# A change to a kernel

A Trainium2 kernel in raw Bass. Each change is traced through the code before it is run; then its result is given, and at the end why.

## The inputs

From the reference program:

~~~python
D_MODEL = 1024
BATCH = 1
SEQ = 256
DEPTH = 2
DEC_BATCH = 8
DEC_SEQ = 1
PAST_LEN = 2048
PAGE_SIZE = 128
S5_WIDTH = D_MODEL // 2
S5_GROUP = 16
S5_GROUPS = S5_WIDTH // S5_GROUP
S5_STATE = 64
GDN_HEAD_DIM = 128
GDN_WIDTH = D_MODEL // 2
GDN_HEADS = GDN_WIDTH // GDN_HEAD_DIM
GDN_CONV = 4
GDN_CHUNK = 64
QKV_WIDTH = 3 * GDN_WIDTH
D_FF = (7 * D_MODEL) // 2
N_EXPERTS = 8
TOP_K = 2
N_DENSE = (DEPTH + 1) // 2
N_MOE = DEPTH // 2
N_MOD = 6
NORM_EPS = 1e-6
L2_EPS = 1e-6
IN_SIZES = (S5_WIDTH, QKV_WIDTH, GDN_WIDTH, GDN_HEADS, GDN_HEADS, D_MODEL, D_MODEL)
IN_COLS = S5_WIDTH + QKV_WIDTH + GDN_WIDTH + 2 * GDN_HEADS + 2 * D_MODEL
kernel_name = 'hybrid_s5_gdn_adaln_moe_step'
~~~

The reference program's inputs, by name, type and shape:

~~~text
x_prompt: float32 [1, 256, 1024]
x_sample: float32 [8, 1, 1024]
c_prompt: float32 [1, 1024]
c_sample: float32 [8, 1024]
state_s5_re: float32 [2, 8, 32, 64]
state_s5_im: float32 [2, 8, 32, 64]
state_gdn: float32 [2, 8, 4, 128, 128]
state_conv: float32 [2, 8, 3, 1536]
g_mix: float32 [2, 1024]
g_ffn: float32 [2, 1024]
g_final: float32 [1024]
w_ada: float32 [2, 1024, 6144]
b_ada: float32 [2, 6144]
w_in: float32 [2, 1024, 4616]
s5_lambda_re: float32 [2, 32, 64]
s5_lambda_im: float32 [2, 32, 64]
s5_log_dt: float32 [2, 32]
s5_b_re: float32 [2, 32, 64, 16]
s5_b_im: float32 [2, 32, 64, 16]
s5_c_re: float32 [2, 32, 16, 64]
s5_c_im: float32 [2, 32, 16, 64]
s5_d: float32 [2, 512]
w_s5_glu: float32 [2, 512, 2048]
gdn_conv_w: float32 [2, 4, 1536]
gdn_a_log: float32 [2, 4]
gdn_dt_bias: float32 [2, 4]
gdn_norm_w: float32 [2, 128]
w_gdn_out: float32 [2, 512, 1024]
w_out: float32 [2, 1024, 1024]
w_ffn_gate_up: float32 [1, 1024, 7168]
w_ffn_down: float32 [1, 3584, 1024]
w_router: float32 [1, 1024, 8]
b_router: float32 [1, 8]
w_exp_gate_up: float32 [1, 8, 1024, 7168]
w_exp_down: float32 [1, 8, 3584, 1024]
~~~

## The kernel

This version passes the check below. Parts that the changes do not touch are left out, as marked.

~~~python
import math
from contextlib import ExitStack
import numpy as np
import concourse.bass as bass
from concourse import mybir
ALU = mybir.AluOpType
ACT = mybir.ActivationFunctionType
AX = mybir.AxisListType
F32 = mybir.dt.float32
F32R = mybir.dt.float32r
I32 = mybir.dt.int32
P = 128
# ... lines 13 to 16 left out
KD = D // P
# ... lines 18 to 28 left out
FF = 7 * D // 2
FT = FF // P
NE = 8
# ... lines 32 to 34 left out
SLOT = 8
# ... lines 36 to 52 left out
UP_S, DOWN_S = 2 * FT * KD // SLOT, FT * KD // SLOT
FFN_S = UP_S + DOWN_S
# ... lines 55 to 58 left out
NCH = FT // 4
# ... lines 60 to 64 left out
for _n, _w in (("g_mix", KD), ("g_ffn", KD), ("b_ada", ADA_T), ("s5_d", UT), ("conv_w", TAPS * QT), ("gdn_w", 1),
               ("lam_re", JT), ("lam_im", JT), ("log_dt", JT), ("a_log", NH), ("dt_bias", NH), ("g_final", KD),
               ("b_router", NE), ("quad", 4)):
# ... lines 68 to 72 left out
def trunk_program(nc, x_in, c_in, cols_in, masks_in, iota_in, sel_in, bpk_in, cpk_in, bt_in, s5s_in, gdn_in, conv_in,
                  wab_in, wr_in, w_in, y_out, s5_out, gdnp_out, gdns_out, conv_out):
    with ExitStack() as ctx:
        def sb(name, shape, dt=F32):
            return ctx.enter_context(nc.sbuf_tensor(name, shape, dt))
        sems = {}
        def sem(name):
            if name not in sems:
                sems[name] = ctx.enter_context(nc.semaphore(name))
            return sems[name]
# ... lines 83 to 87 left out
        arena = sb("arena", [P, 2 * FT * N])
# ... lines 89 to 95 left out
        selw = sb("selw", [P, NE, NE])
# ... lines 97 to 104 left out
        wr = sb("wr", [P, KD, NE])
# ... lines 106 to 123 left out
        rt = sb("rt", [P, 3, NE])
        rtx = sb("rtx", [P, 12, NE])
        pick = sb("pick", [P, 2, 3, NE + 2])
        cnt = sb("cnt", [1, 1], I32)
        ywt = sb("ywt", [P, 1])
        bank = [ctx.enter_context(nc.psum_tensor(f"bank{b}", [P, 512], F32)) for b in range(8)]
# ... lines 130 to 169 left out
        ahi, alo = over("ahi", [P, FT, N], arena_at, 0), over("alo", [P, FT, N], arena_at, FT * N)
# ... lines 171 to 184 left out
        acc = cv[:, 0:KD, :]
        QUAD = 4 * CAP
        ea = ar(2 * B1, NCH, TT * P)
        at_e = 2 * B1 + NCH * TT * P
        erow = ar(at_e, 3, TT, P)
        srow = ar(at_e + 3 * TT * P, 2, TT, P)
        ys = ar(at_e + 5 * TT * P, D)
        ring2 = over("ring2", [P, ERING - RING, SLOT * P], where(whi), 0, F32)
        yh = over("yh", [P, D], arena_at, at_e + 6 * CH)
        yl = over("yl", [P, D], slab_at, QT * (3 + N) + KD * N + 4)
        dcT = over("dcT", [P, N], arena_at, at_e + 6 * CH + D)
        dsel = over("dsel", [P, 3, QUAD], arena_at, at_e + 6 * CH + D + N)
        dw = ar(at_e + 6 * CH + D + N + 3 * QUAD, 3, CAP)
        iota = ar(at_e + 6 * CH + D + N + 3 * QUAD + 3 * CAP, PASSES * CAP)
        gx = ar(at_e + 6 * CH + D + N + 3 * QUAD + 3 * CAP + PASSES * CAP, KD, QUAD)
        def col(l, name, i=0, w=None):
            at, width = COLS[name]
            return cols[:, l, at + i:at + i + (width - i if w is None else w)]
        full = [sem(f"full{b}") for b in range(8)]
        free = [sem(f"free{b}") for b in range(8)]
        group, order, reads = {}, [], [0] * 8
        ROT = 7
        def open_bank(pe, name, readers=1):
            b = len(order) % ROT
            if reads[b]:
                pe.wait_ge(free[b], reads[b])
            reads[b] += readers
            group[name] = (b, len(order) // ROT + 1, reads[b])
            order.append(name)
            return bank[b]
        def filled(eng, name):
            b, n, _ = group[name]
            eng.wait_ge(full[b], n)
            return bank[b]
        def gives(ins, name):
            ins.then_inc(free[group[name][0]], 1)
        def one_left(eng, name):
            b, _, n = group[name]
            eng.wait_ge(free[b], n - 1)
        def taken(eng, name):
            b, _, n = group[name]
            eng.wait_ge(free[b], n)
        landed = [sem(f"landed{r}") for r in range(RING)]
        landed2 = [sem(f"landed2_{r}") for r in range(ERING - RING)]
        used = sem("slots_used")
        class Stream:
            pos, blk, owed = 0, 0, False
        stream = Stream()
        def weights(pe):
            r = stream.pos % RING
            if stream.blk == 0:
                pe.wait_ge(landed[r], 16 * (stream.pos // RING + 1))
            b = stream.blk
            stream.blk += 1
            if stream.blk == SLOT:
                stream.pos, stream.blk = stream.pos + 1, 0
            return ring[:, r, b * P:(b + 1) * P]
        def mm(pe, out, rhs, start, stop):
            first = stream.blk == 0
            w = weights(pe)
            ins = pe.matmul(out, w, rhs, start=start, stop=stop)
            if first and stream.owed:
                ins.then_inc(used, 1)
            if first:
                stream.owed = True
            return ins
        count = {}
        def then(eng, ins, name):
            count[name] = count.get(name, 0) + 1
            ins.then_inc(sem(name), 1)
            eng.wait_ge(sem(name), count[name])
        def takes(eng, ins, name):
            gives(ins, name)
            b, _, n = group[name]
            eng.wait_ge(free[b], n)
        LOADS = ("x", "c", "cols", "masks", "iota", "route", "states")
        for b in range(8):
            sem(f"full{b}")
        ld = {n: sem(f"in_{n}") for n in LOADS}
        block = ctx.enter_context(nc.Block())
# ... lines 265 to 278 stand in the diff
        def up_bank(c, r):
            return bank[TT * (c % 2) + r]
        def down_bank(r):
            return bank[TT + r]
        def quarter(j, r):
            return (j, r) if j < TT else (r, TT)
        def rounds_of(eng, body):
            body.begin(0, 0, None)
            for e in range(NE):
                body(e, e - 1, e // 4, e, e % 4, None)
            body.finish(NE - 1)
            eng.wait_ge(sem("cnt_done"), 1)
            most = eng.value_load(cnt[0:1, 0:1])
            with eng.If(most > CAP):
                with eng.Fori(1, PASSES) as a:
                    body.begin(a * (NE + 1) - 1, a * NP, a)
                    with eng.Fori(0, NP) as i:
                        for s in range(4):
                            body(a * NE + i * 4 + s, a * (NE + 1) - 1 + i * 4 + s, a * NP + i, i * 4 + s, s, a)
                    body.end(a * (NE + 1) - 1 + NE, a)
                body.spilled()
        ADAS = [(0, 0)] + ADA_IN[0] + [ADA_LATE[0]] + ADA_IN[1] + [ADA_LATE[1]]
        def chunk_after(m):
            return [c for c in range(NCH) if m == KD * (c + 1)]
        def place(m):
            p = m % ERING
            return ring[:, (MIX1_END + p) % RING, :] if p < RING else ring2[:, p - RING, :]
        def place_sem(m):
            p = m % ERING
            return landed[(MIX1_END + p) % RING] if p < RING else landed2[p - RING]
        def place_count(q, m):
            p = m % ERING
            before = len([n for n in range(MIX1_END) if n % RING == (MIX1_END + p) % RING]) if p < RING else 0
            return q * (16 * FFN_S // ERING) + 16 * (before + m // ERING + 1)
        Y_AFTER = [7, 11, 15]
        def unit_at(l, u):
            at, k = (FFN0_END if l else ADA_S) + UT + S5_STEPS + ADA_S * len(ADA_IN[l]), 0
            for step, n in UNITS.items():
                k += n
                if u < k:
                    return at + u
                at += LATE.get(step, 0)
        def glu_at(l, i):
            return out_at(l, 0) - GLU_S + i
        def out_at(l, i):
            return (MIX1_END if l else MIX0_END) - OUT_S + i
        def units(step):
            steps = list(UNITS)
            at = sum(UNITS[s] for s in steps[:steps.index(step)])
            return range(at, at + UNITS[step])
        def ada_ends(l):
            n = len(ADA_IN[l])
            return [2 * -(-ADA_S * (i + 1) // (2 * n)) - 1 for i in range(n)]
        def count_rms(tag):
            return {("mix", 0): 1, ("ffn", 0): 2, ("mix", 1): 3, ("ffn", 1): 4, ("end", 0): 5}[tag]
        @block.tensor
        def _(pe):
            def rms(tag):
                if tag == ("mix", 0):
                    pe.wait_ge(sem("ones_done"), 1)
                ps = open_bank(pe, ("rms",) + tag)
                for k in range(KD):
                    pe.wait_ge(sem("sq_done"), KD * (count_rms(tag) - 1) + k + 1)
                    ins = pe.matmul(ps[:, 0:N], ones[:, :], xsq[:, k, :], start=k == 0, stop=k == KD - 1)
                    if tag == ("ffn", 0) and k == 0:
                        ins.then_inc(sem("spl_used"), SPL - 1)
                ins.then_inc(full[group[("rms",) + tag][0]], 1)
                if tag in WARM:
                    name = ("warm",) + tag
                    ps = open_bank(pe, name, 0)
                    for i in range(WARM[tag]):
                        ins = pe.matmul(ps[:, 0:N], ones[:, :], xT[:, i % KD, :], start=True, stop=True)
                    close(ins, name)
            def close(ins, name):
                ins.then_inc(full[group[name][0]], 1)
            def project(name, rhs, kt, readers=1):
                ps = open_bank(pe, name, readers)
                for k in range(kt):
                    ins = mm(pe, ps[:, 0:N], rhs(k), k == 0, k == kt - 1)
                close(ins, name)
# ... lines 359 to 414 left out
            def ada_slots(n):
                for _ in range(n):
# ... lines 417 to 420 left out
                    for jj in range(2):
# ... lines 422 to 424 left out
                        ins = pe.matmul(bank[7][32 * j:32 * j + 32, :], cT[:, at // 2, :],
# ... lines 426 to 441 left out
            def mixer(l):
# ... lines 443 to 511 left out
                def fill(step):
                    for u in units(step):
                        unit(u)
                    if step != "y":
                        ada_slots(LATE.get(step, 0))
# ... lines 517 to 773 left out
            def dense():
                drained()
                BODY = 4 * RING
                with pe.Fori(0, UP_S // BODY) as it:
                    for s in range(BODY):
                        f, half = s // 2, s % 2
                        pe.wait_ge(sem("lo_done"), it * BODY + (s + 1))
                        if half == 0:
                            pe.wait_ge(sem("act_done"), it * (BODY // 2) + f if f >= 2 else it * (BODY // 2 - 1 + f) + 1)
                        for k in range(KD):
                            if s == 0:
                                pe.wait_ge(sem("hl_done"), k + 2)
                            ins = split_product(bank[2 * (f % 2) + half][:, 0:N],
                                                lambda t: t[:, s % SPL, k * P:(k + 1) * P], hh[:, k, :], hl[:, k, :],
                                                k == 0, k == KD - 1, k == 0)
                        if half:
                            ins.then_inc(sem("up_full"), 1)
                for m in range(KD):
                    if m >= 2:
                        pe.wait_ge(sem("down_taken"), m - 1)
                    for k in range(FT):
                        b = m * FT + k
                        s, i = UP_S + b // SLOT, b % SLOT
                        if i == 0:
                            pe.wait_ge(sem("lo_done"), s + 1)
                        if m == 0 and k % 2 == 0:
                            pe.wait_ge(sem("al_done"), k + 2)
                        ins = split_product(bank[4 + m % 2][:, 0:N], lambda t: t[:, s % SPL, i * P:(i + 1) * P],
                                            ahi[:, k, :], alo[:, k, :], k == 0, k == FT - 1, i == 0)
                    ins.then_inc(sem("down_full"), 1)
                pe.wait_ge(sem("down_taken"), KD)
                stream.pos += FFN_S
            def experts_setup():
                pe.wait_ge(ld["route"], 32)
                pe.wait_ge(sem("h_smp"), 4)
                ps = [open_bank(pe, ("rl", g)) for g in range(3)]
                for k in range(KD):
                    pe.wait_ge(sem("h_act"), 2 * KD + k + 1)
                    for g in range(3):
                        m = P if g < 2 else NB
                        ins = narrow(ps[g][0:m, 0:NE], hT[:, k, P * g:P * g + m], wr[:, k, :], k == 0, k == KD - 1)
                        if k == KD - 1:
                            close(ins, ("rl", g))
                for g in range(3):
                    m = P if g < 2 else NB
                    for half in range(2):
                        name = ("ht", g, half)
                        ps = open_bank(pe, name, 2)
                        for k in range(4):
                            ins = pe.transpose(ps[0:m, k * P:(k + 1) * P], hT[:, 4 * half + k, P * g:P * g + m], ident)
                        close(ins, name)
                pe.wait_ge(sem("sel_done"), 1)
                ps = open_bank(pe, ("rank",))
                for g in range(4):
                    m = P if g != 2 else NB
                    o = ps[0:m, 8 * g:8 * g + 8]
                    for a in range(min(g, 3)):
                        ka = P if a < 2 else NB
                        ins = pe.matmul(o, ones[0:ka, 0:m], rt[0:ka, a, :], start=a == 0, stop=g == 3 and a == 2)
                    if g < 3:
                        ins = pe.matmul(o, upper[0:m, 0:m], rt[0:m, g, :], start=g == 0, stop=True)
                close(ins, ("rank",))
                drained()
            class Experts:
                def gather(self, m, pg, banks):
                    if m == 0:
                        pe.wait_ge(sem("dsel_done"), pg * 1 + 1)
                    if m >= 5:
                        pe.wait_ge(sem("gx_done"), pg * KD + (m - 4))
                    for t in range(3):
                        for src in (hth, htl):
                            ins = pe.matmul(bank[banks[m]][:, 0:QUAD], src[:, t, m * P:(m + 1) * P], dsel[:, t, :],
                                            start=t == 0 and src is hth, stop=t == 2 and src is htl)
                    ins.then_inc(sem("gather_full"), 1)
                def combine(self, m, g, b):
                    if m == 0:
                        pe.wait_ge(sem("ye_done"), g * 2 + 2)
                    pe.matmul(b[:, 0:N], yh[:, m * P:(m + 1) * P], dcT[:, :], start=True, stop=False)
                    pe.matmul(b[:, 0:N], yl[:, m * P:(m + 1) * P], dcT[:, :],
                              start=False, stop=True).then_inc(sem("down_full"), 1)
                def begin(self, g, pg, a):
                    if a is None:
                        for m in range(KD):
                            self.gather(m, pg, FIRST_BANK)
                def end(self, g, a):
                    for m in range(KD):
                        pe.wait_ge(sem("down_taken"), g * KD + (KD + m - 1))
# ... lines 861 to 866 stand in the diff
                                pe.wait_ge(sem("ye_done"), g * 2 + m // 4 + 1)
                            if t:
                                if m == KD - 1:
                                    pe.wait_ge(sem("x_ffn"), KD + 1)
                                o = bank[LAST[m]][:, 0:SEQ]
                            else:
                                o = bank[4][:, NB * m:NB * m + NB]
                            for i, part in enumerate((yh, yl)):
                                ins = pe.matmul(o, part[:, m * P:(m + 1) * P], dcT[:, n0:n1], start=i == 0, stop=i == 1)
                            if t:
                                ins.then_inc(sem("down_full"), 1)
                        if t == 0:
                            ins.then_inc(sem("smp_full"), 1)
                def spilled(self):
                    pass
                def __call__(self, q, g, pg, e, sub, a):
                    expert(self, q, g, pg, e, sub, a)
            def expert(self, q, g, pg, e, sub, a):
                returns = a is not None or q > 0
                ahead = a is None and sub == 3 and e < NE - 1
                def slot_products(s, x, first, last):
                    w = place(s)
                    for r in range(TT):
                        for j in range(4):
                            t, c = quarter(j, r)
                            o = up_bank(s // KD, r) if s < UP_S else down_bank(r)
                            ins = pe.matmul(o[32 * j:32 * j + 32, 0:DQ], x(t), w[:, DQ * c:DQ * c + DQ],
                                            start=first, stop=last)
                    ins.then_inc(sem("e_used"), 1)
                def turn(c):
                    pe.wait_ge(sem("act_done"), q * NCH + (FT + 1 + c + 1))
                    for r in range(TT):
# ... lines 899 to 921 stand in the diff
                    for m in range(KD):
                        self.gather(m, pg, GATHER_BANK)
                    pe.wait_ge(sem("gx_done"), pg * KD + KD)
                mine = CAP * sub
                for s in range(UP_S):
                    c, k = s // KD, s % KD
# ... lines 928 to 942 stand in the diff
                    s, c, i = UP_S + f, f // 4, f % 4
                    pe.wait_ge(place_sem(s), place_count(q, s))
                    if f == 0:
                        pe.wait_ge(sem("act_done"), q * NCH + (FT + 1 + NCH - 1))
                    if i == 0:
                        pe.wait_ge(sem("turned_done"), q * NCH + (c + 1))
                    at = lambda t: P * i + 32 * t if i < TT else P * t + CAP
                    slot_products(s, lambda t: ea[:, c, at(t):at(t) + 32], f == 0, f == FT - 1)
                    between(s)
            mixer(0)
            rms(("ffn", 0))
            dense()
            mixer(1)
            rms(("ffn", 1))
            experts_setup()
            rounds_of(pe, Experts())
            for k in range(KD):
                pe.wait_ge(sem("sq_done"), KD * (count_rms(("end", 0)) - 1) + k + 1)
                ins = pe.matmul(bank[4][:, 0:N], ones[:, :], xsq[:, k, :], start=k == 0, stop=k == KD - 1)
            ins.then_inc(sem("end_full"), 1)
        @block.sync
        def _(sp):
            def segment(n0, n1, before, gone, each):
                def load(n, at=None):
                    sp.dma_start(ring[:, n % RING, :], w_in[n if at is None else at]).then_inc(landed[n % RING], 16)
                for n in range(n0, n0 + RING):
                    before(n - RING)
                    load(n)
                whole = (n1 - n0 - RING) // RING
                with sp.Fori(0, whole) as i:
                    for r in range(RING):
                        sp.wait_ge(sem(gone), i * RING + (each + r + 1))
                        load(n0 + RING + r, i * RING + (n0 + RING + r))
                for n in range(n0 + RING * (whole + 1), n1):
                    sp.wait_ge(sem(gone), each + n - n0 - RING + 1)
                    load(n)
            def mixer_slot(l, n0, n1):
                def wait(n):
                    if n == n1 - 1:
                        filled(sp, ("wo", l, KD - 1))
                    else:
                        sp.wait_ge(used, (MIX0_END - 1) * l + n - n0 + 1)
                return wait
            first = ADA_S + RING
            for n in range(first):
                if n >= RING:
                    sp.wait_ge(used, n - RING + 1)
                sp.dma_start(ring[:, n % RING, :], w_in[n]).then_inc(landed[n % RING], 16)
            sp.dma_start(cpk[:, :, :, :], cpk_in[0]).then_inc(sem("c5_in"), 16)
            sp.dma_start(bt[:, :, :, :], bt_in[0]).then_inc(sem("bt_in"), 16)
            sp.dma_start(bpk[:, :, :, :], bpk_in[0]).then_inc(sem("b_in"), 16)
            sp.dma_start(wab[:, :, :, :], wab_in).then_inc(ld["states"], 16)
            sp.dma_start(s5s[:, :, :, :, :], s5s_in).then_inc(ld["states"], 16)
            sp.dma_start(conv0[:, :, :, :, :], conv_in).then_inc(ld["states"], 16)
            sp.dma_start(selw[:, :, :], sel_in).then_inc(ld["route"], 16)
            sp.dma_start(wr[:, :, :], wr_in).then_inc(ld["route"], 16)
            segment(first, MIX0_END, lambda n: sp.wait_ge(used, n + 1), "slots_used", first)
            segment(MIX0_END, FFN0_END, mixer_slot(0, 0, MIX0_END), "lo_done", 0)
            segment(FFN0_END, MIX1_END, lambda n: sp.wait_ge(sem("lo_done"), n - MIX0_END + 1), "slots_used", MIX0_END - 1)
            m1 = mixer_slot(1, FFN0_END, MIX1_END)
            for n in range(MIX1_END, MIX1_END + RING):
                m1(n - RING)
                sp.dma_start(ring[:, n % RING, :], w_in[n]).then_inc(landed[n % RING], 16)
            def expert_weights(q, e, s0, s1):
                for s in range(s0, s1):
                    if not (s0 and s < ERING):
                        sp.wait_ge(sem("e_used"), q * FFN_S + (s - ERING + 1))
                    sp.dma_start(place(s), w_in[e * FFN_S + (MIX1_END + s)]).then_inc(place_sem(s), 16)
            expert_weights(0, 0, RING, FFN_S)
            for e in range(1, NE):
                expert_weights(e, e, 0, FFN_S)
            sp.wait_ge(sem("cnt_done"), 1)
            most = sp.value_load(cnt[0:1, 0:1])
            with sp.If(most > CAP):
                with sp.Fori(1, PASSES) as a:
                    with sp.Fori(0, NE) as e:
                        expert_weights(a * NE + e, e, 0, FFN_S)
            for k in range(0, KD, 2):
                sp.wait_ge(sem("y_done"), k + 2)
                sp.dma_start(y_out[:, k:k + 2, :], hT[:, k:k + 2, :]).then_inc(sem("y_out"), 16)
            sp.wait_ge(sem("y_out"), 16 * KD // 2)
        @block.scalar
        def _(act):
# ... lines 1026 to 1049 left out
            def ada_copy(n):
# ... lines 1051 to 1053 left out
                act.activation(adas[:, :], bank[7][:, :], ACT.Copy).then_inc(sem("ada_copied"), 1)
# ... lines 1055 to 1255 left out
            def dense_tile(it, f):
                act.wait_ge(sem("up_full"), it * (BODY // 2) + (f + 1))
                act.wait_ge(sem("act_done"), it * (BODY // 2) + (f + 1))
                act.activation(sg[:, f % 2, :], bank[2 * (f % 2)][:, 0:N], ACT.Silu).then_inc(sem("silu_done"), 1)
                act.wait_ge(sem("act_done"), it * (BODY // 2) + (f + 2))
                act.activation(ahi[:, bass.ds(it * (BODY // 2) + f, 1), :], sg[:, f % 2:f % 2 + 1, :],
                               ACT.Copy).then_inc(sem("ah_done"), 1)
            with act.Fori(0, UP_S // BODY) as it:
# ... lines 1264 to 1269 left out
            for s in range(UP_S + LAG, FFN_S):
# ... lines 1271 to 1292 left out
            class Experts:
                def gathered(self, m, pg, banks):
                    act.wait_ge(sem("gather_full"), pg * KD + (m + 1))
                    act.activation(gx[:, m, :], bank[banks[m]][:, 0:QUAD], ACT.Copy).then_inc(sem("gx_done"), 1)
                def rows(self, g, q, a):
                    act.wait_ge(sem("ywt_done"), g + 1)
                    act.wait_ge(sem("e_used"), q * FFN_S)
                    if a is not None or q > 1:
                        act.wait_ge(sem("ye_done"), g * 2)
# ... lines 1302 to 1308 left out
                def begin(self, g, pg, a):
                    if a is None:
                        for m in range(KD):
                            self.gathered(m, pg, FIRST_BANK)
                def end(self, g, a):
                    self.rows(g, a * NE + NE, a)
                def finish(self, g):
                    self.rows(g, NE, None)
                def spilled(self):
                    act.wait_ge(sem("x_spill"), (KD + 2) * (PASSES - 1))
                def __call__(self, q, g, pg, e, sub, a):
                    expert(self, q, g, pg, e, sub, a)
            def expert(self, q, g, pg, e, sub, a):
                for m in range(FFN_S + 1):
                    if m == 0 and a is not None and sub == 0:
                        for k in range(KD):
                            self.gathered(k, pg, GATHER_BANK)
                    if m == ROWS and (a is not None or q):
                        self.rows(g, q, a)
                    for c in chunk_after(m):
                        act.wait_ge(sem("e_used"), q * FFN_S + m)
                        act.wait_ge(sem("act_done"), q * NCH + (FT + c))
# ... lines 1331 to 1333 left out
                    for c in TURN.get(m - 1, ()):
                        act.wait_ge(sem("turned_full"), q * NCH + (c + 1))
                        act.activation(ea[:, c, :], bank[TURN_BANK[c]][:, 0:TT * P], ACT.Copy).then_inc(sem("turned_done"), 1)
                    if a is None and sub == 3 and e < NE - 1:
                        for k in GATHER.get(m - 1, ()):
                            self.gathered(k, pg + 1, GATHER_BANK)
# ... lines 1340 to 1344 left out
        def _(v):
# ... lines 1346 to 1380 left out
            def ts(o, a, s1, s2, op0, op1=ALU.bypass):
                if s2 is None:
# ... lines 1383 to 1928 left out
            def route():
# ... lines 1930 to 1932 left out
                for g in range(3):
                    m = P if g < 2 else NB
                    name = ("rl", g)
                    takes(v, v.tensor_tensor(lg[0:m, g], filled(v, name)[0:m, 0:NE], br[0:m], ALU.add), name)
                v.wait_ge(ld["route"], 32)
                W = [P, 3, NE, NE]
                before, same = ar(at_e, 3, NE, NE), ar(at_e + CH, 3, NE, NE)
# ... lines 1940 to 1947 left out
                v.tensor_tensor(rtx[:, 6:9, :], lg, bc(rtx[:, 9, 0:3, None], [P, 3, NE]),
# ... lines 1949 to 1958 left out
                ps = filled(v, name)[:, 0:32].rearrange("p (g e) -> p g e", e=NE)
# ... lines 1960 to 1965 left out
                v.tensor_copy(pick[:, 0, :, 0:NE], pos).then_inc(sem("cnt_done"), 1)
                v.wait_ge(ld["iota"], 16)
                v.wait_ge(sem("cnt_done"), 1)
            def route_weights():
# ... lines 1970 to 1974 left out
                tt(cw, cw, bc(rtx[:, 9, 0:3, None], [P, 3, NE]), ALU.mult)
                d(v.tensor_copy(pick[:, 1, :, 0:NE], cw))
            class Experts:
                def columns(self, m, a):
                    return iota[0:m, 0:CAP] if a is None else iota[0:m, bass.ds(a * CAP, CAP)]
                def weigh(self, e, a):
                    for t in range(3):
                        m = P if t < 2 else NB
                        p1, c1 = pick[0:m, 0, t, bass.ds(e, 1)], pick[0:m, 1, t, bass.ds(e, 1)]
                        v.tensor_scalar(dw[0:m, t, :], self.columns(m, a), p1, c1, ALU.is_equal,
                                        ALU.mult).then_inc(sem("dw_done"), 1)
# ... lines 1986 to 1992 left out
                    ins.then_inc(sem("dsel_done"), 1)
                def rows(self, g, q, a):
                    v.wait_ge(sem("ywt_done"), g + 1)
                    v.wait_ge(sem("e_used"), q * FFN_S)
                    for r in range(TT):
                        ins = v.tensor_copy(ys[32 * r:32 * r + 32, TT * DQ:D], down_bank(r)[CAP:P, 0:DQ])
                    ins.then_inc(sem("e_ys"), 1)
                def low(self, g):
                    for half in range(2):
                        i = slice(512 * half, 512 * half + 512)
                        v.wait_ge(sem("yh_done"), g * 2 + (half + 1))
                        v.scalar_tensor_tensor(yl[0:CAP, i], ys[0:CAP, i], ywt[0:CAP, 0:1], yh[0:CAP, i].bitcast(F32),
                                               ALU.mult, ALU.subtract).then_inc(sem("ye_done"), 1)
                def add(self, m, g, b):
                    v.wait_ge(sem("down_full"), g * KD + (KD + m + 1))
                    v.tensor_tensor(acc[:, m, :], acc[:, m, :], b[:, 0:N],
                                    ALU.add).then_inc(sem("down_taken"), 1)
                def begin(self, g, pg, a):
                    if a is None:
                        self.choose(0, a)
                        route_weights()
                    else:
                        v.memset(acc, 0.0).then_inc(sem("acc_zero"), 1)
                        v.wait_ge(sem("acc_zero"), a)
                        v.memset(ywt[:, :], 0.0)
                        for r in range(TT):
                            ins = v.memset(down_bank(r)[:, 0:DQ], 0.0)
                        ins.then_inc(sem("ywt_done"), 1)
                    self.weigh(0, a)
                def end(self, g, a):
                    self.rows(g, a * NE + NE, a)
                    self.low(g)
                    for m in range(KD):
                        self.add(m, g, bank[6 + m % 2])
                    v.wait_ge(sem("down_taken"), g * KD + 2 * KD)
                    xs, e, gate = self.samples()
                    v.tensor_tensor(e, acc[:, :, SEQ:N], gate, ALU.mult).then_inc(sem("x_spill"), 1)
                    v.wait_ge(sem("x_spill"), a * (KD + 2) - (KD + 1))
                    v.tensor_tensor(xs, xs, e, ALU.add).then_inc(sem("x_spill"), 1)
                    for k in range(KD):
                        self.onto(k, acc[:, k, 0:SEQ]).then_inc(sem("x_spill"), 1)
                    v.wait_ge(sem("x_spill"), a * (KD + 2))
                def samples(self):
                    e = tmp[:, 0, 0:KD * NB].rearrange("p (k b) -> p k b", b=NB)
                    return xT[:, :, SEQ:N], e, mods[:, 1, 40:40 + KD, 1:1 + NB]
                def onto(self, k, src):
                    return v.scalar_tensor_tensor(xT[:, k, 0:SEQ], src, mods[:, 1, 40 + k, 0:1], xT[:, k, 0:SEQ],
                                                  ALU.mult, ALU.add)
                def early(self, k):
                    if k == 0:
                        v.wait_ge(sem("down_taken"), NE * KD)
                        xs, e, gate = self.samples()
                        d(v.tensor_tensor(e, acc[:, :, SEQ:N], gate, ALU.mult))
                        d(v.tensor_tensor(xs, xs, e, ALU.add))
                    d(self.onto(k, acc[:, k, 0:SEQ]))
                def finish(self, g):
                    self.rows(g, NE, None)
                    self.low(g)
                    xs, e, gate = self.samples()
                    v.wait_ge(sem("smp_full"), 1)
                    d(v.tensor_tensor(e, bank[4][:, 0:KD * NB].rearrange("p (k b) -> p k b", b=NB), gate, ALU.mult))
                    d(v.tensor_tensor(xs, xs, e, ALU.add))
                    for k in range(KD):
                        v.wait_ge(sem("down_full"), g * KD + (KD + k + 1))
                        self.onto(k, bank[LAST[k]][:, 0:SEQ]).then_inc(sem("x_ffn"), 1)
                    v.wait_ge(sem("x_ffn"), 2 * KD)
                    v.tensor_copy(ini[:, 3:4], e[:, 0, 0:1]).then_inc(sem("down_taken"), KD)
                def spilled(self):
                    pass
                def __call__(self, q, g, pg, e, sub, a):
                    expert(self, q, g, pg, e, sub, a)
            def expert(self, q, g, pg, e, sub, a):
                for m in range(FFN_S):
                    if m == 0 and a is not None and sub == 0:
                        self.choose(e, a)
                    if m == ROWS and (a is not None or q):
                        self.rows(g, q, a)
                        self.low(g)
                    for c in chunk_after(m):
                        v.wait_ge(sem("silu_done"), q * NCH + (FT + c + 1))
# ... lines 2073 to 2088 stand in the diff
            v.wait_ge(ld["masks"], 16)
            mixer(0)
            def low(m, count):
                v.wait_ge(sem("hi_done"), count)
                v.tensor_tensor(wlo[:, m % SPL, :], ring[:, (low.base + m) % RING, :], whi[:, m % SPL, :].bitcast(F32),
                                ALU.subtract).then_inc(sem("lo_done"), 1)
            low.base = MIX0_END
            def hidden_low(k):
                v.wait_ge(sem("hh_done"), k + 2)
                v.wait_ge(sem("h_scaled"), KD + k + 1)
                v.scalar_tensor_tensor(hl[:, k, 0:SEQ], hT[:, k, 0:SEQ], mods[:, 0, 24 + k, 0:1],
                                       hh[:, k, 0:SEQ].bitcast(F32), ALU.add, ALU.subtract).then_inc(sem("hl_done"), 1)
            def hidden(k):
                if k == 0:
                    v.wait_ge(sem("hh_done"), 1)
                    v.tensor_tensor(hl[:, :, SEQ:N], hT[:, :, SEQ:N], hh[:, :, SEQ:N].bitcast(F32),
                                    ALU.subtract).then_inc(sem("hl_done"), 1)
                else:
                    hidden_low(k - 1)
            v.tensor_copy(ini[:, 2:3], rstd[:, 0:1]).then_inc(sem("act_done"), 1)
            low(0, 1)
            norm(0, "ffn", "g_ffn", 24, hidden)
            hidden_low(KD - 1)
            for s in range(1, LAG):
                low(s, s + 1)
            BODY = 4 * RING
            def dense_tile(it, f):
                v.wait_ge(sem("silu_done"), it * (BODY // 2) + (f + 1))
                v.tensor_tensor(sg[:, f % 2, :], sg[:, f % 2, :], bank[2 * (f % 2) + 1][:, 0:N],
                                ALU.mult).then_inc(sem("act_done"), 1)
                v.wait_ge(sem("ah_done"), it * (BODY // 2) + (f + 1))
                i = bass.ds(it * (BODY // 2) + f, 1)
                v.tensor_tensor(alo[:, i, :], sg[:, f % 2:f % 2 + 1, :], ahi[:, i, :].bitcast(F32),
                                ALU.subtract).then_inc(sem("al_done"), 1)
            with v.Fori(0, UP_S // BODY) as it:
                for s in range(BODY):
                    low(s + LAG, it * BODY + (s + LAG + 1))
                    if s >= 2 and s % 2 == 0:
                        dense_tile(it, s // 2 - 1)
                dense_tile(it, BODY // 2 - 1)
            def down(m):
                v.wait_ge(sem("down_full"), m + 1)
                return bank[4 + m % 2], lambda ins: ins.then_inc(sem("down_taken"), 1)
            done = 0
            for s in range(UP_S + LAG, FFN_S):
                low(s, s + 1)
                if s == UP_S + 5:
                    s5_times(1)
                if s == UP_S + 8:
                    s5_decay(1)
                if s == UP_S + 12:
                    s5_angle(1)
                if s == UP_S + 15:
                    s5_rotation(1)
                if s == UP_S + 18:
                    s5_factor(1)
                if s == UP_S + 21:
                    s5_gain(1)
                if s == UP_S + 24:
                    s5_gain_imag(1)
                while done < KD and (FT * (done + 1) - 1) // SLOT + SPL <= s - UP_S:
                    residual(down, 40, "x_ffn", mods[:, 0], [done])
                    done += 1
            residual(down, 40, "x_ffn", mods[:, 0], range(done, KD))
            mixer(1)
            norm(1, "ffn", "g_ffn", 24)
            route()
            rounds_of(v, Experts())
            v.wait_ge(sem("end_full"), 1)
            d(mean_root(bank[4], 4, D))
            v.tensor_copy(ini[:, 3:4], ssb[:, 0:1]).then_inc(sem("ss_done"), 1)
            v.wait_ge(sem("root_done"), 5)
            d(v.reciprocal(rstd[:, :], rstd[:, :]))
            for k in range(KD):
                v.scalar_tensor_tensor(hT[:, k, :], xT[:, k, :], col(0, "g_final", k, 1), rstd[:, :],
                                       ALU.mult, ALU.mult).then_inc(sem("y_done"), 1)
        @block.gpsimd
        def _(pool):
            def p(ins):
                then(pool, ins, "p")
# ... lines 2169 to 2279 left out
def _const():
# ... lines 2281 to 2290 left out
    sel = np.broadcast_to((np.arange(NE)[None, :] < np.arange(NE)[:, None]).astype(np.float32), (P, NE, NE)).copy()
    return masks, iota, sel
def layouts(i):
# ... lines 2294 to 2327 left out
    wr = i["w_router"][0].reshape(KD, P, NE).transpose(1, 0, 2)
# ... lines 2329 to 2332 left out
    for l in L:
# ... lines 2334 to 2343 left out
        for step, n in UNITS.items():
            m = LATE.get(step, 0)
# ... lines 2346 to 2350 left out
    for e in range(NE):
        parts += [i["w_exp_gate_up"][0, e].reshape(KD, P, 2, NCH, 4, P).transpose(3, 0, 1, 4, 2, 5).reshape(UP_S, P, D),
# ... lines 2353 to 2380 left out
~~~

## The check

Each version is built for the chip and then run in the instruction-level simulator with its race detector on. The run must end, and the outputs must be finite and agree with the reference within bounds. A version can fail by a data race, a semaphore race, a deadlock, NaN or inf, wrong values, a read of memory that it has not written, or a refusal by the build. The simulator fills memory that was never written with NaN and refuses most reads of bytes that still belong to an earlier tile.

## Change 1, to the kernel above

~~~diff
--- before.py
+++ after.py
@@ -265,14 +265,14 @@
         WARM = {("ffn", 0): 11, ("mix", 1): 7, ("ffn", 1): 12}
         LAG = SPL - 1
         ROWS = 0
-        BACK = {4: (0, 1, 2, 3, 4), 20: (5, 6, 7)}
-        BACK_BANK = (6, 7, 3, 4, 5, 3, 4, 5)
+        BACK = {20: (0, 1, 2), 36: (3, 4, 5), UP_S + 4: (6, 7)}
+        BACK_BANK = (3, 4, 5, 3, 4, 5, 1, 2)
         TURN = {20: (0, 1), 36: (2, 3), UP_S + 4: (4, 5, 6)}
         TURN_BANK = (6, 7, 6, 7, 6, 7, 0)
-        DCT, DCT_BANK = 36, 3
+        DCT, DCT_BANK = UP_S + 4, 1
         LAST = (0, 1, 2, 3, 5, 6, 7, 0)
-        EARLY = range(24, 24 + 4 * KD, 4)
-        GATHER = {UP_S + 4: (0, 1), UP_S + 8: (2, 3, 4, 5, 6), UP_S + 12: (7,)}
+        EARLY = range(UP_S + 6, UP_S + 6 + 2 * KD, 2)
+        GATHER = {UP_S + 8: (0, 1, 2, 3, 4), UP_S + 12: (5, 6, 7)}
         GATHER_BANK = (1, 2, 6, 7, 0, 1, 2, 6)
         FIRST_BANK = (6, 7, 3, 4, 5, 6, 7, 3)
         NP = NE // 4
@@ -861,6 +861,8 @@
                         self.combine(m, g, bank[6 + m % 2])
                     pe.wait_ge(sem("down_taken"), g * KD + 2 * KD)
                 def finish(self, g):
+                    pe.wait_ge(sem("down_taken"), g * KD + KD)
+                    pe.wait_ge(sem("dcT_done"), NE)
                     for t, (n0, n1) in enumerate(((SEQ, N), (0, SEQ))):
                         for m in range(KD):
                             if t == 0 and m % 4 == 0:
@@ -899,23 +901,29 @@
                         ins = pe.transpose(bank[TURN_BANK[c]][:, P * r:P * r + P], erow[:, c % 3, r, :], ident)
                     ins.then_inc(sem("turned_full"), 1)
                 def between(s):
+                    if s == min(BACK) and sub == 0:
+                        pe.wait_ge(sem("gx_done"), pg * KD + KD)
+                    if s == DCT:
+                        pe.wait_ge(sem("act_done"), q * NCH + (FT + 1 + NCH))
+                    for m in BACK.get(s, ()) if returns else ():
+                        self.combine(m, g, bank[BACK_BANK[m]])
                     if TURN.get(s, (0,))[0]:
                         pe.wait_ge(sem("turned_done"), q * NCH + TURN[s][0])
                     for c in TURN.get(s, ()):
                         turn(c)
-                    if s in BACK and BACK[s][0] == 0 and sub == 0:
-                        pe.wait_ge(sem("gx_done"), pg * KD + KD)
-                    for m in BACK.get(s, ()) if returns else ():
-                        self.combine(m, g, bank[BACK_BANK[m]])
                     if s == DCT:
+                        if returns:
+                            pe.wait_ge(sem("down_taken"), g * KD + (KD + 7))
                         pe.wait_ge(sem("dw_done"), g * 3 + 6)
                         for t in range(3):
                             m = P if t < 2 else NB
                             ins = pe.transpose(bank[DCT_BANK][0:CAP, P * t:P * t + m], dw[0:m, t, :], ident[0:m, 0:m])
                         ins.then_inc(sem("dcT_full"), 1)
                     if ahead and s in GATHER:
-                        if GATHER[s][0]:
+                        if GATHER[s][0] == 0:
                             pe.wait_ge(sem("turned_done"), q * NCH + NCH)
+                            pe.wait_ge(sem("dcT_done"), q * 1 + 1)
+                            pe.wait_ge(sem("down_taken"), g * KD + 2 * KD)
                         for m in GATHER[s]:
                             self.gather(m, pg + 1, GATHER_BANK)
                 if a is not None and sub == 0:
@@ -928,15 +936,17 @@
                     pe.wait_ge(place_sem(s), place_count(q, s))
                     if sub == 0 and c == 0:
                         pe.wait_ge(sem("gx_done"), pg * KD + (k + 1 if a is None and q == 0 else max(k + 1, 7)))
+                    if s == 0 and returns:
+                        pe.wait_ge(sem("dcT_done"), q * 1)
+                        pe.wait_ge(sem("down_taken"), g * KD + KD)
                     if c == 1 and k == 0 and returns:
                         pe.wait_ge(sem("e_ys"), g * 2 + 2)
-                        pe.wait_ge(sem("down_taken"), g * KD + (KD + 5))
                     if c >= 2 and k == 0:
                         pe.wait_ge(sem("act_done"), q * NCH + (FT + 1 + c - 1))
                     if c == 3 and k == 0 and returns:
-                        pe.wait_ge(sem("down_taken"), g * KD + 2 * KD)
-                    if c == 5 and k == 0:
-                        pe.wait_ge(sem("dcT_done"), q * 1 + 1)
+                        pe.wait_ge(sem("down_taken"), g * KD + (KD + 3))
+                    if c == 5 and k == 0 and returns:
+                        pe.wait_ge(sem("down_taken"), g * KD + (KD + 6))
                     slot_products(s, lambda t: gx[:, k, mine + 32 * t:mine + 32 * t + 32], k == 0, k == KD - 1)
                     between(s)
                 for f in range(FT):
@@ -2073,16 +2083,16 @@
                         for r in range(TT):
                             ins = v.tensor_tensor(erow[:, c % 3, r, :], srow[:, c % 2, r, :], up_bank(c, r)[:, P:2 * P], ALU.mult)
                         ins.then_inc(sem("act_done"), 1)
+                    for k in BACK.get(m - 1, ()) if a is not None or q else ():
+                        self.add(k, g, bank[BACK_BANK[k]])
                     if m == DCT + 1:
                         v.wait_ge(sem("dcT_full"), q * 1 + 1)
                         v.tensor_reduce(ywt[0:CAP, 0:1], bank[DCT_BANK][0:CAP, 0:N], AX.X, ALU.max).then_inc(sem("ywt_done"), 1)
                         v.tensor_scalar(dcT[0:CAP, :], bank[DCT_BANK][0:CAP, 0:N], 0.0, None, ALU.is_gt).then_inc(sem("dcT_done"), 1)
-                    for k in BACK.get(m - 1, ()) if a is not None or q else ():
-                        self.add(k, g, bank[BACK_BANK[k]])
+                        self.weigh(e + 1, a)
                     if a is None and e == NE - 1 and m in EARLY:
                         self.early(EARLY.index(m))
                     if m == UP_S:
-                        self.weigh(e + 1, a)
                         if a is None and sub == 3 and e < NE - 1:
                             self.choose(e + 1, a)
             v.memset(ones[:, :], 1.0).then_inc(sem("ones_done"), 1)
~~~

### Trace

1. The diff in order.
   - Constants: BACK moves from slots 4 and 20 to 20, 36 and 60. BACK_BANK becomes 3,4,5,3,4,5,1,2. DCT moves from slot 36, bank 3, to slot 60, bank 1. EARLY and GATHER move later.
   - `finish` on PE: waits on `down_taken` and `dcT_done`.
   - `between`: the returns (`combine`) move ahead of TURN. A `gx_done` wait is tied to `min(BACK)`, an `act_done` wait to `s == DCT`, a `down_taken` wait precedes the dcT transposes, and two waits precede the gathers.
   - The c == 1 `down_taken` wait and the unconditional c == 5 `dcT_done` wait go.
   - Vector: the `add` loop precedes the DCT block, and `weigh(e + 1)` moves from m == UP_S to m == DCT + 1.

2. Numbers: KD = 8, FT = 28, UP_S = 56, FFN_S = 84, NCH = 7, NE = 8. The line defining TT is left out. `quarter`, `down_bank(r)[CAP:P]` and the offsets `32 * t` and `P * t + CAP` fit TT = 3 and CAP = 96. Thus `up_bank(c, r)` is banks 0-2 for even c and 3-5 for odd c, and `down_bank` is 3-5. Chunk c occupies slots 8c to 8c+7: chunk 1 is slots 8-15 on banks 3-5, chunk 2 slots 16-23 on 0-2, chunk 3 slots 24-31 on 3-5.

3. Do the Vector and PE counts of `dw_done` still meet? `weigh` gives 3 per call: `begin` makes 3, and each expert 3 more at m = 61. PE wants `g * 3 + 6` with g = q - 1, so 3(q + 1): 3 for q = 0, 6 for q = 1, 24 for q = 7. Expert q - 1 issued the last needed call. At m = 61 Vector has waited for `dcT_full` first, so the transposes have finished reading `dw` before it is rewritten. At e = 7 the pick column is 8, inside width NE + 2. No cycle arises, and the overwrite is ordered.

4. Can slot 60 deadlock? PE issues combines 6 and 7, then waits `turned_done` 4, turns 4, 5, 6, then waits `down_taken` at `g*8 + 15`. Vector at m = 61 runs add(6) and add(7) before waiting for `dcT_full`, giving 15 and 16. Dense left 8, and each g adds 8, so the totals agree. The swapped Vector order is what keeps this alive. Bank 1 is then free for the transposes, since add(6) has read it. Chunk 6's readers of banks 0-2 are covered by `act_done` at `FT + 1 + NCH`. Closed.

5. Are the other consumers of those banks held? At c == 3, `KD + 3` covers adds 0-2 on banks 3-5. At c == 5, `KD + 6` covers adds 3-5. The down slots then find banks 3-5 free of returns, and f == 0 waits for chunk 5. The gathers begin at slot 64, after `dcT_done` q + 1 and `down_taken` `g*8 + 16`, so banks 1 and 2 are clear. `finish` waits `down_taken` 64 and `dcT_done` 8, both reached by expert 7. EARLY starts at m = 62, after add(7) at m = 61, and its 64 is met. These close.

6. Now the first return, slot 20 of q = 1, g = 0. Who last used banks 3-5? Slots 8-15 wrote chunk 1 there. Its readers are ACT's chunk work after `e_used` reaches `q * FFN_S + 16`, and Vector's `v.tensor_tensor(erow[:, c % 3, r, :], srow[:, c % 2, r, :], up_bank(c, r)[:, P:2 * P], ALU.mult)`, whose last instruction raises `act_done`. Does anything make PE wait for those reads before `combine(0, g, bank[3])`?

7. Count `act_done`. Dense leaves 1 + 28 = FT + 1. For q = 1 chunk 0 makes it 7 + FT + 2 and chunk 1 makes it 7 + FT + 3. The up loop at c = 2, k = 0 waits `q * NCH + (FT + 1 + c - 1)`, which is 7 + FT + 2: chunk 0 only. Chunk 1 is awaited by `turn(1)`, whose `FT + 1 + c + 1` gives FT + 3, and by c == 3, k == 0 at slot 24. In `between(20)` the combines now stand above the turns, so neither has run. The added `act_done` wait is under `s == DCT`, slot 60 only.

8. Could another wait imply it? `combine` for m = 0 waits `ye_done` `g*2 + 2`; Vector raises that in `low`, called at m == ROWS == 0, before its chunk 1 work at m = 16. The s == 0 waits concern the previous expert, and `e_ys` the previous down rows. The `gx_done` wait is only for sub == 0, and counts gathers. The weight wait for slot 20 depends on `e_used` from PE itself and a DMA. `turned_done` is awaited after the combines, and `TURN[20][0]` is 0, so it is skipped anyway. Nothing orders Vector's chunk 1 read before the combine.

9. Do the bytes meet? `combine` writes `b[:, 0:N]` of bank 3 on all partitions, N at least SEQ = 256; Vector reads columns 128-255 of that bank, on all partitions. `start=True` overwrites. The Trainium skill's PSUM page states that a TensorE write and a VectorE or ScalarE access to one bank and quadrant at once raise a collision and must be semaphore-guarded. Before the change, slot 20's combines on banks 3, 4, 5 came after `turn(1)`, so that turn's wait protected them; the reorder removes that protection.

10. Slot 36 repeats it: combines 3, 4, 5 on banks 3-5 follow only the c = 4 wait, `FT + 1 + 3`, meaning chunk 2. Chunk 3 used those banks and its `FT + 1 + 4` comes from `turn(3)`, now later. Slot 60 alone is guarded.

11. Weighing: q = 0 skips returns, so q = 1, slot 20 is the first place. PE issues five slots of chunk 2 before it, which may give the readers time, but no semaphore enforces that; a detector working from ordering sees it on every schedule. If overlap occurred, values would also be lost, later than the report. No deadlock or build refusal precedes it. The forecast is a PSUM race between `combine` and chunk 1's readers.

Verdict before the run: it fails with a data race (chance of passing: 10 in 100).

### Result

The version failed with a data race.

~~~text
PsumBankConflict: PSUM bank conflict (core 0): PE WRITE(bank3) and the earlier Activation READ(bank3) both use PSUM bank 3, partitions 0-31, and nothing orders them: the earlier instruction is Activation instruction #574 and engine PE is only synchronized with Activation instructions through #573.
Prior Instruction I-24867 : ACT Activation wait:S[act_done]>=36 out=[dt.float32@arena_set+6272:[[14784, 128], [1, 128]]] in=[dt.float32@bank3_set:[[512, 128], [1, 128]], 0, 1, 0] func=ActivationFunctionType.Silu 
Current Instruction I-7866 :  PE Matmult wait:S[ye_done]>=2 out=[dt.float32@bank3_set:[[512, 128], [1, 264]]] in=[dt.float32r@dcT_85_set:[[264, 128], [1, 264]], dt.float32r@yh_83_set:[[1024, 128], [1, 128]]] start_tensor_calc=True stop_tensor_calc=False tile_size=(128, 128) tile_position=(0, 0) 
~~~

## Trying a fix

Steps 6 to 8 found it. The Activation's `act_done` wait of 36 is 7 + 28 + 1, so q = 1, chunk 1, its Silu read of bank3; PE's `ye_done` wait of 2 marks `combine(0, 0, bank[3])`. Step 10's slot 36 needs the same guard: every BACK slot must await finished chunks.

~~~diff
--- before.py
+++ after.py
@@ -904,6 +904,6 @@
                     if s == min(BACK) and sub == 0:
                         pe.wait_ge(sem("gx_done"), pg * KD + KD)
-                    if s == DCT:
-                        pe.wait_ge(sem("act_done"), q * NCH + (FT + 1 + NCH))
+                    if s in BACK:
+                        pe.wait_ge(sem("act_done"), q * NCH + (FT + 1 + s // KD))
                     for m in BACK.get(s, ()) if returns else ():
                         self.combine(m, g, bank[BACK_BANK[m]])
~~~

`s // KD` gives 2, 4 and 7 at slots 20, 36 and 60, so the waits cover chunks 0-1, 0-3 and 0-6; slot 60 keeps its old count. Vector waits for `silu_done` before raising `act_done`, so ACT's reads are covered as well. The turns at slots 20 and 36 already await the same counts, and Vector reaches them before the returning adds, so no deadlock is added. The remaining risk is a hidden fault in left-out lines around the moved `weigh` or EARLY. Chance of passing: 86 in 100.

The patched version passed the check.

The run confirms that waiting for `act_done` before the combines clears the reported conflict; the patched version was not run on a chip. The patch cures the fault and keeps the new slots and order. At q = 0 no combine runs, so there the waits at slots 20 and 36 only hold turns 0 and 2 for the following chunk too. The slot 36 guard was not tested alone.

## Why change 1 failed

The Trainium skill's PSUM page rules that a TensorE write meeting a ScalarE or VectorE access in one bank and quadrant is a collision, with wrong data. Before the change, the wait in `turn(1)` stood above slot 20's combines and kept the readers of banks 3, 4 and 5 ahead of them. A run on a chip could go wrong whenever the readers lag; none is shown.

The trace in hindsight. Step 7 decided it, with 37 awaited against 38 needed; step 9 found the moved turn. Two side remarks are false for the first trips. Step 8: "The s == 0 waits concern the previous expert"; at q = 1 the `down_taken` value is 8, which dense already gave. Step 3: "Expert q - 1 issued the last needed call"; at q = 0 `begin` issued it. Neither moves the finding. Step 2 inferred TT and CAP from their printed uses, as the lines that define them are left out; the message bears out bank 3 for chunk 1. Step 10's second fault, slot 36, is real by the code, but no run showed it; the patched version waits there for chunk 3, since 36 // 8 = 4.

To carry over. When PSUM writes are moved ahead of a block that begins with a wait, count which chunk's readers that wait covered, and check whether any remaining wait, on that semaphore or on another, orders those reads before the moved write.
